# A change to a kernel

A Trainium2 kernel in raw Bass. Each change is traced through the code before it is run; then its result is given, and at the end why.

## The inputs

From the reference program:

~~~python
D_MODEL = 1024
BATCH = 1
SEQ = 1024
DEPTH = 1
DEC_BATCH = 8
DEC_SEQ = 4
PAST_LEN = 1024
PAGE_SIZE = 128
N_HEADS = 8
HEAD_DIM = 64
KV_HEADS = 4
ATT_WIDTH = N_HEADS * HEAD_DIM
IDX_HEADS = 8
IDX_DIM = 64
TOPK_MAX = 256
Q_BLOCK = 128
HG_HEADS = 4
HG_KDIM = 128
HG_VDIM = 128
HG_KWIDTH = HG_HEADS * HG_KDIM
HG_VWIDTH = HG_HEADS * HG_VDIM
HG_CHUNK = 64
D_FF = 2816
ROPE_THETA = 10000.0
NORM_EPS = 1e-6
_SEGMENTS = (ATT_WIDTH, KV_HEADS * HEAD_DIM, KV_HEADS * HEAD_DIM,
             IDX_HEADS * IDX_DIM, IDX_DIM, IDX_HEADS,
             HG_KWIDTH, HG_KWIDTH, HG_VWIDTH, HG_VWIDTH,
             D_MODEL, D_MODEL)
IN_COLS = sum(_SEGMENTS)
kernel_name = 'hybrid_dsa_hgrn2_macaron_step'
F32 = jnp.float32
~~~

The reference program's inputs, by name, type and shape:

~~~text
x_prompt: float32 [1, 1024, 1024]
x_sample: float32 [8, 4, 1024]
cache_k: float32 [1, 80, 128, 4, 64]
cache_v: float32 [1, 80, 128, 4, 64]
cache_idx_k: float32 [1, 80, 128, 64]
state_hgrn: float32 [1, 8, 4, 128, 128]
page_table: int32 [8, 8]
hg_lower_bound: float32 [2, 512]
ffn1_norm: float32 [1, 1024]
ffn1_w_gate: float32 [1, 1024, 2816]
ffn1_w_up: float32 [1, 1024, 2816]
ffn1_w_down: float32 [1, 2816, 1024]
mix_norm: float32 [1, 1024]
w_in: float32 [1, 1024, 5704]
q_norm: float32 [1, 64]
k_norm: float32 [1, 64]
hg_norm: float32 [1, 128]
w_branch_attn: float32 [1, 512, 1024]
w_branch_hgrn: float32 [1, 512, 1024]
w_out: float32 [1, 1024, 1024]
ffn2_norm: float32 [1, 1024]
ffn2_w_gate: float32 [1, 1024, 2816]
ffn2_w_up: float32 [1, 1024, 2816]
ffn2_w_down: float32 [1, 2816, 1024]
~~~

## The kernel

This version passes the check below. Parts that the changes do not touch are left out, as marked.

~~~python
import math
from contextlib import ExitStack
import numpy as np
import concourse.bass as bass
from concourse import mybir
from concourse.bass import DynSlice
F32 = mybir.dt.float32
F32R = mybir.dt.float32r
I32 = mybir.dt.int32
ACT = mybir.ActivationFunctionType
ALU = mybir.AluOpType
AX = mybir.AxisListType
P = 128
# ... lines 14 to 16 left out
TILES = SEQ // P
TT = TILES + 1
DB, DT = 8, 4
NS = DB * DT
T = SEQ + NS
CH = 352
NCH = T // CH
TP = 1152
CHW = 384
# ... lines 26 to 41 left out
        for sem in self.cleared:
# ... lines 43 to 46 left out
    def sb(self, name, shape, dt=F32, side=None, align=32):
        return self.stack.enter_context(self.nc.sbuf_tensor(f"{self.tag}_{name}", shape, dt, side=side, align_bytes=align))
    def ps(self, name, shape, dt=F32):
        return self.stack.enter_context(self.nc.psum_tensor(f"{self.tag}_{name}", shape, dt))
    def sem(self, name):
        self.sems.append(self.nc.alloc_semaphore(name=f"{self.tag}_{name}"))
        return self.sems[-1]
# ... lines 54 to 56 left out
        for sem in Scope.retired:
# ... lines 58 to 64 left out
    for _ in range(count):
        nc.tensor.matmul(out, ident[:, :], ident[:, :], start=True, stop=True)
RAW = 3
# ... lines 68 to 84 left out
def feed_forward(nc, tag, xT, hhi, hlo, gain, w_gate, w_up, w_down, ident, ones, x_in=None, gain_row=None, next_gain=None,
# ... lines 86 to 90 left out
    with Scope(nc, tag) as s:
# ... lines 92 to 102 left out
        room = s.sb("room", [P, (KD + 1 if given else 12) * CHW])
# ... lines 104 to 139 left out
        if y_out is not None:
            row_stored = [s.sem(f"row_stored{n}") for n in range(2)]
            low_turned, high_turned = s.sem("low_turned"), s.sem("high_turned")
# ... lines 143 to 162 left out
        def _(sp):
            def load(i, u, wait=True):
                if wait:
                    sp.wait_ge(w_lo_done, 6 * i + u - RAW + 1)
                if u < 4:
                    src = gate_or_up(w_gate, w_up, i, u)
                    dst = raw[:, u % RAW, :].rearrange("p (k f) -> p k f", k=KD)
                else:
                    src = wd[DynSlice(2 * i + u - 4, 1)].rearrange("a p n -> (a p) n")
                    dst = raw[:, u % RAW, :]
                sp.dma_start(dst, src).then_inc(raw_loaded[u % RAW], 16)
# ... lines 174 to 252 left out
        def _(act):
# ... lines 254 to 265 left out
            def keep_x_low(n):
                act.wait_ge(x_turned, 2 * n + 1)
                nc.scalar.activation(xT[:, 0:HALF, tokens(n)], dn[:, 0, :].rearrange("p (a b) -> p a b", b=P)[:, :, 0:width(n)],
                                     ACT.Copy).then_inc(x_low_kept, 1)
            def keep_y_hi(n):
                for h in range(2):
                    act.wait_ge(y_turned, 2 * n + h + 1)
                    nc.scalar.activation(hhi[:, h * HALF:(h + 1) * HALF, tokens(n)], dn[:, 2 + h, :].rearrange(
                        "p (a b) -> p a b", b=P)[:, :, 0:width(n)], ACT.Copy).then_inc(y_hi_kept, 1)
# ... lines 275 to 291 left out
            def h_hi(e, which=(0, 1)):
# ... lines 293 to 295 left out
                for h in which:
                    act.wait_ge(scaled, 2 * (e - E0) + h + 1)
                    k = slice(h * HALF, (h + 1) * HALF)
                    nc.scalar.activation(hhi[:, k, cols(c)], full[:, k, 0:size(c)], ACT.Copy).then_inc(h_hi_done, 1)
            def hi(i, u):
# ... lines 301 to 306 left out
                nc.scalar.activation(whi[:, u, :], raw[:, u % RAW, :], ACT.Copy).then_inc(w_hi_done, 1)
# ... lines 308 to 388 left out
            if y_out is not None:
                for n in range(TT):
                    act.wait_ge(high_turned, n + 1)
# ... lines 392 to 396 left out
        def _(dve):
            steps = [0]
            def done(ins):
                ins.then_inc(step, 1)
                steps[0] += 1
                dve.wait_ge(step, steps[0])
# ... lines 403 to 572 left out
            if y_out is not None:
                n = 0
                for c in range(NCH):
                    for k in range(KD):
                        add_down(LAST, c * KD + k)
                        if c and k == 1 or c == NCH - 1 and k == KD - 1:
                            while n < tiles_within(c - 1 if k == 1 else c):
                                dve.wait_ge(low_turned, n + 1)
# ... lines 581 to 586 left out
        def _(pe):
# ... lines 588 to 607 left out
            def turn_back(n):
                pe.wait_ge(down_added, added_through(next(c for c in range(NCH) if n < tiles_within(c))))
                w = width(n)
                for h in range(2):
# ... lines 612 to 618 left out
                    m.then_inc((low_turned, high_turned)[h], 1)
# ... lines 620 to 726 left out
HD = 64
HEADS, KV = 8, 4
CW = 256
SROW = P - NS
CHUNKS = [("v", 768, 0), ("q", 0, 0), ("hv", 2632, 0), ("q", 256, 2), ("hv", 2888, CW), ("k", 512, 0), ("qi", 1024, 0),
# ... lines 732 to 745 left out
        self.room = scope.sb("hand", [P, RAW, UNIT], side="right")
# ... lines 747 to 756 left out
def token_projections(nc, hhi, hlo, w_in, q_gain, k_gain, cos, sin, ident, qT_d, kT_d, qiT_d, kiT_d, wi_d, hv_d,
# ... lines 758 to 762 left out
    with Scope(nc, "tok") as s:
# ... lines 764 to 783 left out
        turned = s.ps("turned", [P, 2, 4, P])
# ... lines 785 to 819 left out
        def _(sp):
# ... lines 821 to 830 left out
            def store_stage(m):
                c = STEPS[m][0]
                sp.wait_ge(kept_done, count(turns, m + 1))
                dst = {"q": qT_d, "k": kT_d, "qi": qiT_d, "qk": qiT_d}[kind(m)]
                b, at = CHUNKS[c][2], stage_of(c) % 2
                sp.dma_start(dst[b:b + 2].rearrange("b p t -> p b t"), stage[:, at, :, :]).then_inc(stage_stored[at], 16)
# ... lines 837 to 840 left out
            for dst, src in ((gains[:, 0, :], q_gain.partition_broadcast(P)), (gains[:, 1, :], k_gain.partition_broadcast(P)),
                             (cs[:, :, :], cos), (sn[:, :, :], sin)):
                sp.dma_start(dst, src).then_inc(tables_in, 16)
# ... lines 844 to 848 left out
            for m in range(M):
# ... lines 850 to 864 left out
                if kind(m) == "k":
                    dst = k_prompt[at] if n < TILES else k_sample
                    sp.dma_start(dst, o).then_inc(out_stored[m % 4], 16)
                elif kind(m) == "v":
                    dst = v_prompt[at] if n < TILES else v_sample
                    sp.dma_start(dst, o).then_inc(out_stored[m % 4], 16)
                elif kind(m) == "hv":
                    dst = hv_d[n * P:n * P + (P if n < TILES else NS), CHUNKS[c][2]:CHUNKS[c][2] + CW]
                    sp.dma_start(dst, o).then_inc(out_stored[m % 4], 16)
                elif kind(m) == "qk":
                    sp.wait_ge(out_done, m + 1)
                    dst = ki_prompt[at] if n < TILES else ki_sample
                    sp.dma_start(dst, ki_out[rows, n % 2, 0:HD]).then_inc(ki_stored[n % 2], 16)
                    dst = wi_d[n * P:n * P + (P if n < TILES else NS)]
                    sp.dma_start(dst, ki_out[rows, n % 2, 2 * HD:2 * HD + HEADS]).then_inc(ki_stored[n % 2], 16)
# ... lines 880 to 932 left out
        def _(act):
            def hi(c):
                to = weights(whi, c)
                act.wait_ge(w_loaded[c % 2], 16 * ((c + 1) // 2))
                if kind_of(c) == "qk":
                    act.wait_ge(w_loaded[(c + 1) % 2], 16 * (c // 2 + 1))
                    act.wait_ge(proj_done, max(STEPS.index((x, TT - 1)) for x in (c - 2, c - 3)) + 1)
                    nc.scalar.activation(to[:, :, CW:QK], raw[(c + 1) % 2][:, :, 0:KI_COLS], ACT.Copy)
                elif c >= WS:
                    act.wait_ge(proj_done, STEPS.index((c - WS, TT - 1)) + 1)
                nc.scalar.activation(to[:, :, 0:CW], raw[c % 2], ACT.Copy).then_inc(w_hi_done, 1)
# ... lines 944 to 960 left out
            for x in range(2):
                k = slice(x * KD // 2, (x + 1) * KD // 2)
                nc.scalar.activation(whi[:, 0, k, :], hand.first[:, k, :], ACT.Copy).then_inc(first_hi, 1)
            for m in range(M):
# ... lines 965 to 970 left out
                nc.scalar.activation(taken[:, m % 4, :], proj[:, m % 4, 0:CW], ACT.Copy).then_inc(take_done, 1)
# ... lines 972 to 982 left out
        def _(dve):
            steps = [0]
            def done(ins):
                ins.then_inc(step, 1)
                steps[0] += 1
                dve.wait_ge(step, steps[0])
# ... lines 989 to 1003 left out
            for m in range(M):
# ... lines 1005 to 1032 left out
                elif kind(m) == "qk":
# ... lines 1034 to 1042 left out
                    nc.vector.tensor_scalar(ki_out[:, n % 2, 2 * HD:2 * HD + HEADS], ki_in[:, slot, HD:KI_COLS],
                                            float(HEADS) ** -0.5, None, ALU.mult).then_inc(out_done, 1)
# ... lines 1045 to 1059 left out
PADB = P + DT
# ... lines 1061 to 1078 left out
def index_scores(nc, scores, qiT_d, kiT_d, wi_d, pages, pages_in, same_token, new_floor, ident, first, weights):
    with Scope(nc, "idx") as s:
        q_raw = s.sb("q_raw", [P, HEADS, P])
        q_both = s.sb("q_both", [P, 2, HEADS, P], F32R)
# ... lines 1083 to 1085 left out
        w = s.sb("w", [P, TILES, HEADS])
# ... lines 1087 to 1093 left out
        k_raw, wide = relu_room[:, 0:T], relu_room[:, T:T + DB * PADB]
# ... lines 1095 to 1098 left out
        turned = s.ps("turned", [P, 2, 512])
# ... lines 1100 to 1113 left out
        steps = [(t, h) for t in range(2, TILES) for h in range(HEADS)]
# ... lines 1115 to 1122 left out
        def _(sp):
            sp.dma_start(q_new[:, :, :], qiT_d[:, :, SEQ:T].rearrange("b p t -> p b t")).then_inc(q_new_in, 16)
            sp.dma_start(k_raw, kiT_d[0]).then_inc(kiT_in, 16)
# ... lines 1126 to 1132 left out
            for t in range(2, TILES):
                if t >= 3:
                    sp.wait_ge(q_lo_done, t - 2)
                for half in range(2):
                    for e in range(2):
                        sp.dma_start(q_raw[half * HD:(half + 1) * HD, :, :].rearrange("p (b e) t -> p e b t", e=2)[:, e],
# ... lines 1139 to 1141 left out
        def _(pool):
            s.clear_retired(pool)
            pool.wait_ge(k_hi_done, 1)
            nc.gpsimd.tensor_tensor(k_lo[:, :], k_raw, k_hi[:, :], ALU.subtract).then_inc(k_lo_done, 1)
# ... lines 1146 to 1152 left out
            for t in range(2, TILES):
                if t + 2 < TILES:
                    split_lo(pool, t + 2)
                pool.wait_ge(head_added, HEADS * (t - 1))
# ... lines 1157 to 1160 left out
        def _(pe):
            def turn(b):
# ... lines 1163 to 1166 left out
                for x in range(2):
                    for g in range(4):
                        for half in range(2):
                            last = nc.tensor.matmul(turned[half * HD:(half + 1) * HD, x, g * PS:(g + 1) * PS],
                                                    pages[:, PAGES * b + 4 * x + g, :], ident[:, :], start=True, stop=True)
                    last.then_inc(page_turned, 1)
            def by_halves(out, q, b, k_high, k_low):
                terms = ((wide_hi, k_high), (wide_hi, k_low), (wide_lo, k_high))
                for n, (query, key) in enumerate(terms):
                    for half in range(2):
                        r = slice(half * HD, (half + 1) * HD)
                        last = nc.tensor.matmul(out(half), query[r, q], key(r), start=(b == 0 and n == 0),
# ... lines 1179 to 1184 left out
            for b in range(DB):
# ... lines 1186 to 1190 left out
                for x in range(2):
                    cols = slice(x * 512, (x + 1) * 512)
                    by_halves(lambda half: big[:, (3 * half + x) * 512:(3 * half + x + 1) * 512], q, b,
                              lambda r: past_hi[r, b % 2, cols], lambda r: past_lo[r, b % 2, cols])
                cols = slice(SEQ + DT * b, SEQ + DT * (b + 1))
                last = by_halves(lambda half: big[:, (3 * half + 2) * 512:(3 * half + 2) * 512 + DT], q, b,
                                 lambda r: k_hi[r, cols], lambda r: k_lo[r, cols])
                last.then_inc(seq_scored, 1)
            idle_products(nc, turned[:, 0, 0:P], ident, 16)
# ... lines 1200 to 1206 left out
            for a, (t, h) in enumerate(steps):
# ... lines 1208 to 1221 left out
            idle_products(nc, turned[:, 0, 0:P], ident, 28)
        def split_hi(t):
            nc.scalar.wait_ge(q_in, 64 * (t - 1))
            if t >= 4:
                nc.scalar.wait_ge(head_scored, HEADS * (t - 3))
            nc.scalar.activation(q_both[:, t % 2, :, :], q_raw[:, :, :], ACT.Copy).then_inc(q_hi_done, 1)
        @block.scalar
        def _(act):
            act.wait_ge(kiT_in, 16)
            nc.scalar.activation(k_hi[:, :], k_raw, ACT.Copy).then_inc(k_hi_done, 1)
            act.wait_ge(spread_done, 1)
            nc.scalar.activation(wide_hi[:, :], wide, ACT.Copy).then_inc(wide_hi_done, 1)
            for b in range(DB):
                for x in range(2):
# ... lines 1236 to 1239 left out
                    nc.scalar.activation(past_hi[:, b % 2, cols], turned[:, x, :], ACT.Copy).then_inc(past_hi_done, 1)
                if b in (3, 4):
                    act.wait_ge(first.loaded[b - 3], 16)
                    nc.scalar.activation(first.whi[:, b - 3, :], first.raw[:, b - 3, :], ACT.Copy).then_inc(first.hi_done, 1)
# ... lines 1244 to 1246 left out
            for half in range(2):
                nc.scalar.activation(relus[:, half, 0:SW], big[:, half * 1536:half * 1536 + SW], ACT.Relu,
                                     scale=HD ** -0.5).then_inc(sample_relu, 1)
            for a, (t, h) in enumerate(steps):
# ... lines 1251 to 1264 left out
        def _(dve):
# ... lines 1266 to 1273 left out
            for b in range(DB):
                for x in range(2):
                    cols = slice(x * 512, (x + 1) * 512)
                    dve.wait_ge(past_hi_done, 2 * b + x + 1)
                    nc.vector.tensor_tensor(past_lo[:, b % 2, cols], turned[:, x, :], past_hi[:, b % 2, cols],
# ... lines 1279 to 1292 left out
            for a, (t, h) in enumerate(steps):
# ... lines 1294 to 1302 left out
SECTIONS = [("silu", 1608, 2, 0), ("silu", 3144, 2, 4), ("forget", 2120, 2, 8), ("gate", 3656, 8, 16)]
FEATS = 32
def select_keys_and_project(nc, scores, masks, hhi, hlo, w_in, feat_d, table, pages, pages_in, cache_k, first):
    with Scope(nc, "sel") as s:
# ... lines 1307 to 1325 left out
        pairs_before = [sum(x[2] for x in SECTIONS[:n]) for n in range(len(SECTIONS) + 1)]
        stored_per = {"silu": 1, "forget": 2, "gate": 1}
        stored_before = [sum(x[2] * stored_per[x[0]] for x in SECTIONS[:n]) for n in range(len(SECTIONS) + 1)]
        def sections(engine, body, peel_last=False):
            for n, (_, _, pairs, _) in enumerate(SECTIONS):
# ... lines 1331 to 1335 left out
                with engine.Fori(begin, end) as i:
                    body(n, i, i + pairs_before[n], False)
            if peel_last:
                body(len(SECTIONS) - 1, end, end + pairs_before[-2], False, True)
# ... lines 1340 to 1381 left out
        def _(act):
            def hi(u, pair):
                act.wait_ge(w_loaded[u], 16 * pair + 16)
                nc.scalar.activation(whi[:, u, :], raw[:, u, :], ACT.Copy).then_inc(w_hi_done, 1)
            def body(n, i, pair, at_first, last=False):
                kind, _, _, at = SECTIONS[n]
                for u in range(2):
                    if not at_first:
                        stored = stored_before[n] + stored_per[kind] * i
                        act.wait_ge(stage_stored[u], 16 * stored)
# ... lines 1392 to 1412 left out
        def _(dve):
            steps = [0]
# ... lines 1415 to 1423 left out
            def done(ins, at=None):
                ins.then_inc(step, 1)
                steps[0] += 1
                dve.wait_ge(step, steps[0] if at is None else at)
# ... lines 1428 to 1432 left out
            done(nc.vector.tensor_tensor(thr[:, :], flip[:, :], bit[:, 0:1].broadcast_to([P, SLABS]), ALU.bitwise_xor))
            base, per = steps[0], 3
            with dve.Fori(0, 31) as r:
                at = [per * r + (base + 1 + n) for n in range(per)]
                done(nc.vector.tensor_tensor(ahead[:, :], thr[:, :], bit[:, DynSlice(r + 1, 1)].broadcast_to([P, SLABS]),
                                             ALU.bitwise_xor), at[0])
                count_all(r + 1)
                done(nc.vector.scalar_tensor_tensor(drop[:, :], count[:, :], TOPK - 0.5,
                                                    bitf[:, DynSlice(r, 1)].broadcast_to([P, SLABS]), ALU.is_lt, ALU.mult), at[1])
                done(nc.vector.tensor_tensor(thr[:, :], ahead[:, :], drop[:, :], ALU.bitwise_xor), at[2])
            steps[0] = base + per * 31
# ... lines 1444 to 1454 left out
def attention(nc, mixed_d, masks, pages, first_pages_in, table, qT_d, kT_d, v_prompt, v_sample, cache_k, cache_v, causal, own,
              ident, values_in):
    SP_PAGES = 5
    PAGE_SHARES = 4
    LAST_SHARE = 16
    with Scope(nc, "att") as s:
        tile_out = s.sb("tile_out", [P, 2, 4, P])
# ... lines 1462 to 1464 left out
        q_raw = s.sb("q_raw", [P, HEADS, P])
        q_both = s.sb("q_both", [P, 2, HEADS, P], F32R)
# ... lines 1467 to 1473 left out
        past = s.sb("past", [P, 2, 2, PAST])
        logits = s.sb("logits", [P, 2, SW])
        probs_room = s.sb("probs", [P, 3 * SW])
# ... lines 1477 to 1491 stand in the diff
        loaded = {n: s.sem(f"{n}_in") for n in names}
        pages_in = [s.sem(f"pages_in{n}") for n in range(SLOTS)]
        zeroed, spread_done = s.sem("zeroed"), s.sem("spread_done")
# ... lines 1495 to 1497 left out
        s_share, s_new, s_out, s_kept = s.sem("s_share"), s.sem("s_new"), s.sem("s_out"), s.sem("s_kept")
        new_turned, new_kept = s.sem("new_turned"), s.sem("new_kept")
        scored, masked, top_done, bias_done, exp_done = (s.sem("scored"), s.sem("masked"), s.sem("top_done"),
# ... lines 1501 to 1514 stand in the diff
            return (a + 2) % 3
        SCALE = HD ** -0.5
        out_ps = big[:, 4 * 512:5 * 512]
# ... lines 1518 to 1524 stand in the diff
                engine.dma_start(pages[:, PAGES * (b % SLOTS) + g, :], cache[DynSlice(page, 1)].rearrange("a s d -> (a s) d")
                                 ).then_inc(sems[b % SLOTS], 16)
        out_steps = [HEADS * (i + 1) + 4 if i else LAST_SHARE + 2 for i in range(TILES)]
# ... lines 1528 to 1535 left out
        def _(pool):
            s.clear_retired(pool)
            def split_q(i):
                pool.wait_ge(q_in, 32 * i + 32)
                if i >= 2:
                    pool.wait_ge(scored, HEADS * (i - 1))
# ... lines 1542 to 1545 left out
                pool.wait_ge(lo_done, i + 3)
            for G in range(2):
                pool.wait_ge(loaded[f"k{G}"], 32)
                hi, lo = k_hi[:, 2 * G:2 * G + 2, :], k_lo[:, 2 * G:2 * G + 2, :]
# ... lines 1550 to 1560 stand in the diff
                                ("k_new", k_new[:, :, :], kT_d[:, :, SEQ:T].rearrange("b p t -> p b t"))):
                sp.dma_start(dst, src).then_inc(loaded[n], 16)
            def load_q(i):
                t = tile(i)
                if i:
                    sp.wait_ge(lo_done, i + 2)
                for half in range(2):
                    sp.dma_start(q_raw[half * HD:(half + 1) * HD, :, :],
                                 qT_d[:, :, t * P:(t + 1) * P].rearrange("b (e p) t -> p (b e) t", e=2)).then_inc(q_in, 16)
            def store(i):
                t = tile(i)
                sp.wait_ge(out_kept, i + 1)
                sp.dma_start(mixed_d[0:4, :, t * P:(t + 1) * P].rearrange("b p t -> p b t"), tile_out[:, i % 2, :, :]
                             ).then_inc(stored[i % 2], 16)
            for G in range(2):
                for half in range(2):
                    sp.dma_start(k_raw[G][half * HD:(half + 1) * HD],
                                 kT_d[G, :, 0:SEQ].rearrange("(e p) t -> p e t", e=2)).then_inc(loaded[f"k{G}"], 16)
            load_q(0)
# ... lines 1580 to 1593 stand in the diff
                    sp.dma_start(mixed_d[0:4, :, SEQ:T].rearrange("b p t -> p b t"), new_out[:, :, :]).then_inc(new_stored, 16)
            store(TILES - 2)
            store(TILES - 1)
            for n in range(2):
                sp.wait_ge(stored[n], 16 * TILES // 2)
            sp.wait_ge(new_stored, 16)
        @block.tensor
        def _(pe):
            def turn(b):
# ... lines 1603 to 1606 left out
                for f in range(4):
# ... lines 1608 to 1610 left out
                    for g in range(4):
                        last = nc.tensor.transpose(turned[:, x, g * PS:(g + 1) * PS],
# ... lines 1613 to 1634 left out
            def score(a):
                i, h = steps[a]
# ... lines 1637 to 1649 left out
            idle_products(nc, turned[:, 0, 0:P], ident, 22)
# ... lines 1651 to 1653 left out
            for f in range(4):
# ... lines 1655 to 1657 left out
                for g in range(4):
                    last = nc.tensor.transpose(turned[:, x, g * P:(g + 1) * P],
                                               probs[:, G, (4 * x + g) * PS:(4 * x + g + 1) * PS], ident[:, :])
                last.then_inc(page_turned, 1)
            pe.wait_ge(s_new, 2)
            for G in range(2):
                last = nc.tensor.transpose(out_ps[0:NS, G * P:(G + 1) * P],
# ... lines 1665 to 1676 left out
            def mix_pages(share):
                b, share = divmod(share, PAGE_SHARES)
                if share == 0:
                    pe.wait_ge(pages_in[b % SLOTS], 16 * (PAGES * (DB // SLOTS - 1) + SP_PAGES * (b // SLOTS + 1)))
                    pe.wait_ge(values_in[b % SLOTS], 16 * (PAGES - SP_PAGES) * (b // SLOTS + 1))
                lo = share * 2 * PAGES // PAGE_SHARES
# ... lines 1683 to 1689 left out
                                                pages[:, PAGES * (b % SLOTS) + n, kv * HD:(kv + 1) * HD],
                                                p[:, :, DT * b:DT * (b + 1)], start=False,
                                                stop=(b == DB - 1 and G == 1 and n == PAGES - 1))
                if share == PAGE_SHARES - 1:
# ... lines 1694 to 1744 stand in the diff
            for b in range(DB):
                for G in range(2):
                    act.wait_ge(page_turned, 4 * b + 2 * G + 2)
                    if b >= 2:
                        act.wait_ge(seq_scored, b - 1)
                    nc.scalar.activation(past[:, b % 2, G, 512:1024], turned[:, 1, :], ACT.Copy).then_inc(high_kept, 1)
                if b + SLOTS < DB:
                    load_pages(act, cache_k, b + SLOTS, pages_in, range(SP_PAGES, PAGES))
            def exps(a):
                i, h = steps[a]
                n = (tile(i) + 1) * P
# ... lines 1756 to 1763 stand in the diff
                                     scale=SCALE, accum_out=mass[:, (i + 1) % 2, h:h + 1]).then_inc(exp_done, 1)
            act.wait_ge(lo_done, 2)
            for G in range(2):
                act.wait_ge(s_bias, G + 1)
                nc.scalar.activation(probs[:, G, :], logits[:, G, :], ACT.Exp, bias=bias[:, G:G + 1], scale=SCALE,
                                     accum_out=mass[:, 0, G:G + 1]).then_inc(s_exp, 1)
            exps(0)
            for G in range(2):
                act.wait_ge(page_turned, 4 * DB + 2 * G + 2)
                nc.scalar.activation(s_probsT[:, G, 4:8, :].rearrange("p a b -> p (a b)"), turned[:, 1, :], ACT.Copy
                                     ).then_inc(high_kept, 1)
            act.wait_ge(s_new, 2)
# ... lines 1776 to 1788 stand in the diff
                    for G in range(2):
# ... lines 1790 to 1802 stand in the diff
            dve.wait_ge(zeroed, 1)
            dve.wait_ge(loaded["q_new"], 16)
            nc.vector.tensor_copy(spread(wide[:, :]), q_new[:, :, :].rearrange("p h (b j) -> p b h j", j=DT)
                                  ).then_inc(spread_done, 1)
            for b in range(DB):
                for G in range(2):
# ... lines 1809 to 1811 left out
                    nc.vector.tensor_copy(past[:, b % 2, G, 0:512], turned[:, 0, :]).then_inc(low_kept, 1)
# ... lines 1813 to 1819 left out
            for G in range(2):
                dve.wait_ge(s_exp, G + 1)
                nc.vector.reciprocal(share[:, G:G + 1], mass[:, 0, G:G + 1]).then_inc(s_share, 1)
                dve.wait_ge(s_share, G + 1)
                nc.vector.tensor_scalar(probs[:, G, :], probs[:, G, :], share[:, G:G + 1], None, ALU.mult).then_inc(s_norm, 1)
                dve.wait_ge(s_norm, G + 1)
                nc.vector.tensor_tensor(new_probs[:, G, :, :], own_sb[:, :, :],
                                        probs[:, G, PAST:SW].unsqueeze(1).broadcast_to([P, DB, DT]), ALU.mult
                                        ).then_inc(s_new, 1)
            def masked_scores(a):
                i, h = steps[a]
# ... lines 1831 to 1835 left out
                else:
                    dve.wait_ge(exp_done, a - 1)
# ... lines 1838 to 1846 left out
            for G in range(2):
                dve.wait_ge(page_turned, 4 * DB + 2 * G + 1)
                nc.vector.tensor_copy(s_probsT[:, G, 0:4, :].rearrange("p a b -> p (a b)"), turned[:, 0, :]
                                      ).then_inc(low_kept, 1)
            dve.wait_ge(new_turned, 1)
# ... lines 1852 to 1881 stand in the diff
LATE = NL - 2
UW = SEQ // 2 + NS
def recurrence(nc, mixed_d, feat_d, hv_d, state_in, state_prompt, state_sample, bound, hg_gain, resets, level_masks,
# ... lines 1885 to 1887 left out
    with Scope(nc, "hg") as s:
        f = s.sb("f", [P, T])
        G = s.sb("G", [P, T])
# ... lines 1891 to 1926 left out
        turned = s.ps("turned", [P, 512])
        kd_ps, st_ps = turned[:, 0:P], turned[:, P:2 * P]
# ... lines 1929 to 1969 left out
        def heads(engine, unit):
# ... lines 1971 to 1985 left out
        def tile(n):
            return slice(n * P, (n + 1) * P) if n < TILES else slice(SEQ, T)
        def half(x, n, late):
# ... lines 1989 to 2007 left out
        def _(sp):
            sp.dma_start(lb_in[:, :, :], bound).then_inc(bound_in, 16)
            def feat(b, h, u, dst, sem):
                sp.dma_start(dst[:, COLS[u]], feat_d[DynSlice(b + h, 1)][:, :, COLS[u]].rearrange("a p t -> (a p) t")
# ... lines 2012 to 2019 left out
            def load_q(h, u):
                wait(sp, pairs_done, halves_through(h - 1, CHUNKS_OF[u][-1]))
                feat(0, h, u, q, q_loaded)
# ... lines 2023 to 2047 left out
            load_q(0, 0)
# ... lines 2049 to 2053 left out
            load_q(0, 1)
            load_gate(0, 0)
            def unit(h, u, after, before, beyond):
# ... lines 2057 to 2070 left out
                if beyond:
                    load_f(*beyond)
                    load_k(*beyond)
                    load_q(*beyond)
# ... lines 2075 to 2092 left out
        def _(pool):
# ... lines 2094 to 2114 left out
            for n in range(1, LATE + 1):
                last = nc.gpsimd.memset(half(kL[:, n - 1, 0:span(n, 1).stop], n, 1), 0.0)
# ... lines 2117 to 2121 left out
            heads(pool, unit)
# ... lines 2123 to 2128 left out
        def _(act):
# ... lines 2130 to 2140 left out
            def scaled_keys(h, u):
                wait(act, pairs_done, halves_through(h - 1, CHUNKS_OF[u][-1]))
                nc.scalar.activation(kL[:, LATE, COLS[u]], k_in[:, COLS[u]], ACT.Copy, scale=omlb[:, DynSlice(h, 1)]
# ... lines 2144 to 2152 left out
            def decays(h, u, passes):
                U = 2 * h + u
                lo = COLS[u].start
                for n in passes:
# ... lines 2157 to 2173 left out
                    else:
                        k = half(kL[:, n - 1, span(n, u)], n, 0)
# ... lines 2176 to 2196 left out
            def keep_kd(h, n):
# ... lines 2198 to 2204 left out
                nc.scalar.activation(kdT[0:w, n % 2, :], kd_ps[0:w, 0:P], ACT.Copy).then_inc(kdT_ready, 1)
            def keep_o(h, n):
                w = P if n < TILES else NS
                act.wait_ge(o_done, TT * h + n + 1)
                nc.scalar.activation(oT[:, tile(n)], o_ps[:, 0:w], ACT.Copy).then_inc(o_kept, 1)
# ... lines 2210 to 2254 left out
        def _(dve):
# ... lines 2256 to 2283 left out
            def distances(h, u, passes):
                U = 2 * h + u
                lo = COLS[u].start
                for n in passes:
                    if n == 0:
# ... lines 2289 to 2292 left out
                        if u:
                            wait(dve, kd_turned, chunks_through(h - 1, u))
                            ends = G[:, SEQ:T].rearrange("p (n b) -> p n b", b=DT)[:, :, DT - 1:DT]
                            nc.vector.tensor_tensor(kd[:, SEQ:T].rearrange("p (n b) -> p n b", b=DT),
                                                    kk[:, SEQ:T].rearrange("p (n b) -> p n b", b=DT),
                                                    ends.broadcast_to([P, DB, DT]), ALU.add)
                        starts = G[:, lo:lo + SEQ // 2].rearrange("p (c t) -> p c t", t=P)[:, :, HD - 1]
                        last = nc.vector.tensor_scalar(middle[:, u, :], starts, -1.0, None, ALU.mult)
                    else:
# ... lines 2302 to 2304 left out
                        at = at.broadcast_to([P, (x.stop - x.start) // (2 * b), b])
                        wait(dve, qL_ready, (NL - 1) * U)
                        nc.vector.tensor_tensor(blocks(decay[:, n - 1, within(n, u)], n), half(G[:, x], n, 1), at, ALU.subtract)
# ... lines 2308 to 2585 left out
        for G in range(2):
# ... lines 2587 to 2589 left out
def merge(nc, xT, x_in, mixed_d, feat_d, w_attn, w_hgrn, w_out, raw, w_loaded, ident, ones, end, w_gate, w_up, end_gain):
    RING = 3
    with Scope(nc, "merge") as s:
# ... lines 2593 to 2603 left out
        SQUARES = 2 * RING
# ... lines 2605 to 2610 left out
        out_ps = s.ps("out_ps", [P, 4, 512])
# ... lines 2612 to 2699 left out
        def _(act):
            def hi(u):
                nc.scalar.activation(whi[:, u, :], raw[:, u, :], ACT.Copy).then_inc(w_hi_done, 1)
            def square(m):
                for c in range(NCH):
# ... lines 2705 to 2708 left out
                    dst = squares[:, n % SQUARES, :] if m else square_sums[:, c * CH:(c + 1) * CH]
                    nc.scalar.activation(dst, xT[:, m, c * CH:(c + 1) * CH], ACT.Square).then_inc(squared, 1)
# ... lines 2711 to 2715 left out
            def end_hi(u):
                act.wait_ge(end.loaded, 16 * u + 16)
                nc.scalar.activation(end.whi[:, u, :], end_raw, ACT.Copy).then_inc(end.w_hi_done, 1)
            for n, (c, j) in enumerate(parts):
                act.wait_ge(branch_in[n % RING], 16 * (n // RING) + 16)
                nc.scalar.activation(part_of(bhi, c, j), branch[:, n % RING, :, :], ACT.Copy).then_inc(b_hi_done, 1)
# ... lines 2722 to 2750 left out
        def _(dve):
# ... lines 2752 to 2771 left out
            def add(i, u, c):
# ... lines 2773 to 2775 left out
                nc.vector.tensor_tensor(x, x, out_ps[:, y % 3, 0:CH], ALU.add).then_inc(out_added, 1)
            def last_add(n):
                dve.wait_ge(out_done, 18 + n + 1)
                x = xT[:, KD - 2 + n % 2, n // 2 * CH:(n // 2 + 1) * CH]
                nc.vector.tensor_tensor(x, x, out_ps[:, n % 3, 0:CH], ALU.add).then_inc(out_added, 1)
# ... lines 2781 to 2898 left out
def build(nc, a, o):
# ... lines 2900 to 2907 left out
    with Scope(nc, "core") as s:
        ident = s.sb("ident", [P, P])
# ... lines 2910 to 2914 left out
        with Scope(nc, "front") as front:
# ... lines 2916 to 2924 left out
            with Scope(nc, "proj") as proj:
# ... lines 2926 to 2937 left out
                mix = Scope(nc, "mix").__enter__()
# ... lines 2939 to 2971 left out
def shape_tables():
    half = HD // 2
# ... lines 2974 to 3018 left out
~~~

## The check

Each version is built for the chip and then run in the instruction-level simulator with its race detector on. The run must end, and the outputs must be finite and agree with the reference within bounds. A version can fail by a data race, a semaphore race, a deadlock, NaN or inf, wrong values, a read of memory that it has not written, or a refusal by the build. The simulator fills memory that was never written with NaN and refuses most reads of bytes that still belong to an earlier tile.

## Change 1, to the kernel above

~~~diff
--- before.py
+++ after.py
@@ -1477,15 +1477,15 @@
         probs = probs_room[:, :].rearrange("p (n k) -> p n k", n=3)
         new_probs = s.sb("new_probs", [P, 2, DB, DT])
         s_probsT = s.sb("s_probsT", [P, 2, PAGES, P])
-        probsT = s.sb("probsT", [P, 2, TILES, P])
+        probsT = s.sb("probsT", [P, 4, TILES, P])
         new_probsT = s.sb("new_probsT", [NS, 2, P])
-        k_raw = [probsT[:, :, :, :].rearrange("p a b c -> p a (b c)"),
+        k_raw = [probsT[:, 0:2, :, :].rearrange("p a b c -> p a (b c)"),
                  probs_room[:, 0:2 * SEQ].rearrange("p (e t) -> p e t", e=2)]
         top = s.sb("top", [P, 2])
         bias = s.sb("bias", [P, 2])
         mass = s.sb("mass", [P, 2, HEADS])
         share = s.sb("share", [P, HEADS])
-        heads = s.sb("heads", [P, HEADS * HD])
+        share_wide = s.sb("share_wide", [P, HEADS * HD])
         big = s.ps("big", [P, 6 * 512])
         turned = s.ps("turned", [P, 2, 512])
         names = ("q_new", "k_new", "k0", "k1", "v", "v_new", "causal", "own")
@@ -1501,14 +1501,20 @@
                                                          s.sem("bias_done"), s.sem("exp_done"))
         low_turned, high_turned, low_ready, high_ready = (s.sem("low_turned"), s.sem("high_turned"), s.sem("low_ready"),
                                                           s.sem("high_ready"))
-        mixed, share_done, heads_done, out_turned, out_kept = (s.sem("mixed"), s.sem("share_done"), s.sem("heads_done"),
-                                                               s.sem("out_turned"), s.sem("out_kept"))
+        mixed, share_done, share_spread, heads_done, share_turned, out_kept = (
+            s.sem("mixed"), s.sem("share_done"), s.sem("share_spread"), s.sem("heads_done"), s.sem("share_turned"),
+            s.sem("out_kept"))
         stored = [s.sem(f"stored{n}") for n in range(2)]
         new_stored = s.sem("new_stored")
         q_in = s.sem("q_in")
         hi_done, lo_done = s.sem("hi_done"), s.sem("lo_done")
         block = s.block()
-        steps = [(i, h) for i in range(TILES) for h in range(HEADS)]
+        steps = [(i, 4 * G + 2 * g + r) for i in range(TILES) for G in range(2) for r in range(2) for g in range(2)]
+        PAIR = HEADS // 2
+        def pairs_before(a):
+            return a // 2
+        def low_tiles(t):
+            return (t + 2) // 2
         def tile(i):
             return TILES - 1 - i
         def room(a):
@@ -1518,7 +1524,7 @@
         back_ps = big[:, 5 * 512:6 * 512]
         s_out_ps = big[:, 5 * 512:5 * 512 + 4 * NS].rearrange("p (G c) -> p G c", G=2)
         def high_before(a):
-            return sum(1 for i, _ in steps[:a] if tile(i) >= 4)
+            return sum(1 for i, _ in steps[:a] if tile(i) >= 1)
         def load_pages(engine, cache, b, sems, which):
             for g in which:
                 page = engine.value_load(table[0:1, PAGES * b + g:PAGES * b + g + 1], min_val=0, max_val=N_POOL - 1)
@@ -1550,11 +1556,23 @@
                 nc.gpsimd.tensor_copy(hi, k_raw[G]).then_inc(hi_done, 1)
                 pool.wait_ge(hi_done, G + 1)
                 nc.gpsimd.tensor_tensor(lo, k_raw[G], hi, ALU.subtract).then_inc(lo_done, 1)
+            def spread_share(i):
+                pool.wait_ge(share_done, i + 1)
+                if i:
+                    pool.wait_ge(share_turned, i)
+                half = HEADS * HD // 2
+                for G in range(2):
+                    dst = share_wide[:, G * half:(G + 1) * half].rearrange("p (r g d) -> p r g d", r=2, g=2)
+                    src = share[:, 4 * G:4 * G + 4].rearrange("p (g r) -> p r g", g=2).unsqueeze(3)
+                    nc.gpsimd.tensor_copy(dst, src.broadcast_to([P, 2, 2, HD])).then_inc(share_spread, 1)
             split_q(0)
             split_q(1)
             load_values(pool, range(SP_PAGES, PAGES), values_in)
             for i in range(2, TILES):
                 split_q(i)
+                spread_share(i - 2)
+            spread_share(TILES - 2)
+            spread_share(TILES - 1)
         @block.sync
         def _(sp):
             for n, dst, src in (("q_new", q_new[:, :, :], qT_d[:, :, SEQ:T].rearrange("b p t -> p b t")),
@@ -1580,14 +1598,17 @@
             for b in range(SLOTS, DB):
                 sp.wait_ge(page_turned, 4 * (b - SLOTS + 1))
                 load_pages(sp, cache_k, b, pages_in, range(SP_PAGES))
+                if b == DB - 2:
+                    load_q(1)
             for n, dst, src in (("v", v[:, :, :], v_prompt.rearrange("(n p) d -> p n d", p=P)),
                                 ("v_new", v_new[:, :], v_sample), ("own", own_sb[:, :, :], own),
                                 ("causal", causal_sb[:, :], causal)):
                 sp.dma_start(dst, src).then_inc(loaded[n], 16)
-            load_q(1)
+            load_q(2)
             load_values(sp, range(SP_PAGES), pages_in)
             for i in range(2, TILES):
-                load_q(i)
+                if i + 1 < TILES:
+                    load_q(i + 1)
                 store(i - 2)
                 if i == 3:
                     sp.wait_ge(s_kept, 2)
@@ -1694,51 +1715,67 @@
                     last.then_inc(s_out, 1)
             def turn_probs(a):
                 t = tile(steps[a][0])
+                m = low_tiles(t)
                 pe.wait_ge(exp_done, a + 1)
-                for x in range(1 if t < 4 else 2):
-                    if x == 0 and a:
-                        pe.wait_ge(low_ready, a)
-                    if x == 1 and high_before(a):
+                if a:
+                    pe.wait_ge(low_ready, a)
+                for j in range(m):
+                    last = nc.tensor.transpose(turned[:, 0, j * P:(j + 1) * P], probs[:, room(a), j * P:(j + 1) * P], ident[:, :])
+                last.then_inc(low_turned, 1)
+                if t:
+                    if a:
                         pe.wait_ge(high_ready, high_before(a))
-                    for j in range(4 * x, min(4 * x + 4, t + 1)):
-                        last = nc.tensor.transpose(turned[:, x, (j - 4 * x) * P:(j - 4 * x + 1) * P],
+                    for j in range(m, t + 1):
+                        last = nc.tensor.transpose(turned[:, 1, (j - m) * P:(j - m + 1) * P],
                                                    probs[:, room(a), j * P:(j + 1) * P], ident[:, :])
-                    last.then_inc((low_turned, high_turned)[x], 1)
-            def mix(a):
+                    last.then_inc(high_turned, 1)
+            def mix_low(a):
                 i, h = steps[a]
-                t = tile(i)
-                if a == 0:
+                if a == 1:
                     pe.wait_ge(loaded["v"], 16)
-                if h == 0 and i:
-                    pe.wait_ge(heads_done, 2 * i)
+                if a % HEADS == 1 and i:
+                    pe.wait_ge(heads_done, i)
                 pe.wait_ge(low_ready, a + 1)
-                if t >= 4:
-                    pe.wait_ge(high_ready, high_before(a + 1))
-                for j in range(t + 1):
-                    last = nc.tensor.matmul(out_ps[:, h * HD:(h + 1) * HD], probsT[:, a % 2, j, :],
-                                            v[:, j, h // 2 * HD:(h // 2 + 1) * HD], start=(j == 0), stop=(j == t))
-                last.then_inc(mixed, 1)
-            def turn_out(i):
-                pe.wait_ge(heads_done, 2 * i + 2)
+                last = mix_tiles(a, range(low_tiles(tile(i))))
+                if tile(i) == 0:
+                    last.then_inc(mixed, 1)
+            def mix_high(a):
+                t = tile(steps[a][0])
+                pe.wait_ge(high_ready, high_before(a + 1))
+                mix_tiles(a, range(low_tiles(t), t + 1)).then_inc(mixed, 1)
+            def mix_tiles(a, tiles):
+                t = tile(steps[a][0])
+                n = a % HEADS // 2
+                G = n // 2
+                for j in tiles:
+                    for g in range(2):
+                        last = nc.tensor.matmul(out_ps[g * HD:(g + 1) * HD, n * P:(n + 1) * P],
+                                                v[:, j, (2 * G + g) * HD:(2 * G + g + 1) * HD], probsT[:, (a - 1 + g) % 4, j, :],
+                                                start=(j == 0), stop=(j == t))
+                return last
+            def turn_share(i):
+                pe.wait_ge(share_spread, 2 * i + 2)
                 if i:
                     pe.wait_ge(out_kept, i)
                 else:
                     pe.wait_ge(s_kept, 2)
                 for n in range(4):
-                    last = nc.tensor.transpose(back_ps[:, n * P:(n + 1) * P], heads[:, n * P:(n + 1) * P], ident[:, :])
-                last.then_inc(out_turned, 1)
+                    last = nc.tensor.transpose(back_ps[:, n * P:(n + 1) * P], share_wide[:, n * P:(n + 1) * P], ident[:, :])
+                last.then_inc(share_turned, 1)
             for a in range(len(steps) + 5):
                 if 2 <= a < len(steps):
                     score(a)
-                if 2 <= a <= len(steps) + 1:
-                    turn_probs(a - 2)
-                if 3 <= a <= len(steps) + 2:
-                    mix(a - 3)
+                if 5 <= a <= len(steps) + 3 and a % 2 == 1:
+                    mix_low(a - 4)
+                if 6 <= a <= len(steps) + 4 and a % 2 == 0 and tile(steps[a - 5][0]):
+                    mix_high(a - 5)
                 if 1 <= a <= LAST_SHARE:
                     for x in range(DB * PAGE_SHARES // LAST_SHARE):
                         mix_pages((a - 1) * (DB * PAGE_SHARES // LAST_SHARE) + x)
+                if 2 <= a <= len(steps) + 1:
+                    turn_probs(a - 2)
                 if a in out_steps:
-                    turn_out(out_steps.index(a))
+                    turn_share(out_steps.index(a))
         @block.scalar
         def _(act):
             act.wait_ge(spread_done, 1)
@@ -1756,8 +1793,7 @@
                 act.wait_ge(bias_done, a + 1)
                 if a >= 3:
                     act.wait_ge(low_turned, a - 2)
-                    if high_before(a - 2):
-                        act.wait_ge(high_turned, high_before(a - 2))
+                    act.wait_ge(high_turned, high_before(a - 2))
                 if h == 0 and i >= 2:
                     act.wait_ge(share_done, i - 1)
                 nc.scalar.activation(probs[:, room(a), 0:n], logits[:, a % 2, 0:n], ACT.Exp, bias=bias[:, a % 2:a % 2 + 1],
@@ -1776,13 +1812,21 @@
             for a in range(len(steps) + 5):
                 if 0 < a < len(steps):
                     exps(a)
-                if 2 <= a <= len(steps) + 1 and tile(steps[a - 2][0]) >= 4:
+                if a >= 12 and (a - 4) % HEADS == 0:
+                    i = (a - 4) // HEADS - 1
+                    act.wait_ge(mixed, PAIR * (i + 1))
+                    if i >= 2:
+                        act.wait_ge(stored[i % 2], 16 * (i // 2))
+                    nc.scalar.activation(tile_out[:, i % 2, :, :], out_ps.rearrange("p (a b) -> p a b", b=P), ACT.Copy
+                                         ).then_inc(heads_done, 1)
+                if 2 <= a <= len(steps) + 1 and tile(steps[a - 2][0]) >= 1:
                     t = tile(steps[a - 2][0])
+                    m = low_tiles(t)
                     act.wait_ge(high_turned, high_before(a - 1))
-                    if a >= 4:
-                        act.wait_ge(mixed, a - 3)
-                    nc.scalar.activation(probsT[:, a % 2, 4:t + 1, :],
-                                         turned[:, 1, 0:(t - 3) * P].rearrange("p (a b) -> p a b", b=P), ACT.Copy
+                    if a >= 6:
+                        act.wait_ge(mixed, pairs_before(a - 6) + 1)
+                    nc.scalar.activation(probsT[:, (a - 2) % 4, m:t + 1, :],
+                                         turned[:, 1, 0:(t + 1 - m) * P].rearrange("p (a b) -> p a b", b=P), ACT.Copy
                                          ).then_inc(high_ready, 1)
                 if a == LAST_SHARE + 1:
                     act.wait_ge(s_out, DB)
@@ -1790,13 +1834,6 @@
                         nc.scalar.activation(new_out[:, 2 * G:2 * G + 2, :],
                                              s_out_ps[:, G, :].rearrange("p (r t) -> p r t", t=NS), ACT.Copy
                                              ).then_inc(s_kept, 1)
-                if a in out_steps:
-                    i = out_steps.index(a)
-                    act.wait_ge(out_turned, i + 1)
-                    if i >= 2:
-                        act.wait_ge(stored[i % 2], 16 * (i // 2))
-                    nc.scalar.activation(tile_out[:, i % 2, :, :], back_ps.rearrange("p (a b) -> p a b", b=P), ACT.Copy
-                                         ).then_inc(out_kept, 1)
         @block.vector
         def _(dve):
             nc.vector.memset(wide[:, :], 0.0).then_inc(zeroed, 1)
@@ -1852,30 +1889,27 @@
             nc.vector.tensor_copy(new_probsT[:, :, :].rearrange("p a b -> p (a b)"), out_ps[0:NS, 0:2 * P]
                                   ).then_inc(new_kept, 1)
             for a in range(len(steps) + 5):
-                if a >= 11 and (a - 3) % HEADS == 0:
-                    i = (a - 3) // HEADS - 1
+                if a >= 10 and (a - 2) % HEADS == 0:
+                    i = (a - 2) // HEADS - 1
+                    dve.wait_ge(exp_done, HEADS * (i + 1))
                     if i:
-                        dve.wait_ge(heads_done, 2 * i)
+                        dve.wait_ge(share_spread, 2 * i)
                     nc.vector.reciprocal(share[:, :], mass[:, (i + 1) % 2, :]).then_inc(share_done, 1)
-                    dve.wait_ge(share_done, i + 1)
-                    dve.wait_ge(mixed, HEADS * (i + 1))
-                    if i:
-                        dve.wait_ge(out_turned, i)
-                    half = HEADS * HD // 2
-                    for G in range(2):
-                        src = out_ps[:, G * half:(G + 1) * half].rearrange("p (g r d) -> p g r d", g=2, r=2)
-                        dst = heads[:, G * half:(G + 1) * half].rearrange("p (r g d) -> p g r d", g=2, r=2)
-                        w = share[:, 4 * G:4 * G + 4].rearrange("p (g r) -> p g r", g=2).unsqueeze(3)
-                        nc.vector.tensor_tensor(dst, src, w.broadcast_to([P, 2, 2, HD]), ALU.mult).then_inc(heads_done, 1)
                 if 0 < a < len(steps):
                     masked_scores(a)
                 if 2 <= a <= len(steps) + 1:
-                    n = min(tile(steps[a - 2][0]) + 1, 4)
+                    n = low_tiles(tile(steps[a - 2][0]))
                     dve.wait_ge(low_turned, a - 1)
-                    if a >= 4:
-                        dve.wait_ge(mixed, a - 3)
-                    nc.vector.tensor_copy(probsT[:, a % 2, 0:n, :],
+                    if a >= 6:
+                        dve.wait_ge(mixed, pairs_before(a - 6) + 1)
+                    nc.vector.tensor_copy(probsT[:, (a - 2) % 4, 0:n, :],
                                           turned[:, 0, 0:n * P].rearrange("p (a b) -> p a b", b=P)).then_inc(low_ready, 1)
+                if a - 1 in out_steps:
+                    i = out_steps.index(a - 1)
+                    dve.wait_ge(share_turned, i + 1)
+                    dve.wait_ge(heads_done, i + 1)
+                    whole = tile_out[:, i % 2, :, :].rearrange("p a b -> p (a b)")
+                    nc.vector.tensor_tensor(whole, whole, back_ps, ALU.mult).then_inc(out_kept, 1)
 HG = 4
 LEVELS = [64, 32, 16, 8, 4, 2, 1]
 NL = len(LEVELS) + 1
~~~

### Trace

1. The diff, hunk by hunk.
 - 1477: `probsT` goes from 2 to 4 slots, `k_raw[0]` takes slots 0:2, and `heads` becomes `share_wide` at the same size.
 - 1501: semaphores `share_spread` and `share_turned` are added and `out_turned` goes. `steps` is reordered; `PAIR`, `pairs_before` and `low_tiles` are new.
 - 1518: `high_before` counts tiles >= 1.
 - 1550: Pool gains `spread_share`.
 - 1580: SP issues `load_q` earlier.
 - 1694: PE mixes pairs into `out_ps` (bank 4 of `big`) with `v` stationary, and turns the shares into `back_ps` (bank 5).
 - 1756: the `exps` wait on `high_turned` loses its condition.
 - 1776 and 1790: Act copies `out_ps` to `tile_out` (`heads_done`); its old `out_kept` block goes.
 - 1852: DVE does the reciprocal, the low copies and the final multiply (`out_kept`).

2. Slots and space. `probsT` grows by 2*8*128*4 = 8192 bytes per partition, and the whole total cannot be formed because many declarations are left out. `k_raw[0]` aliases slots 0 and 1. Could a probability copy overwrite keys that Pool still reads? The first copies follow `low_turned`/`high_turned`, which follow `exp_done`, and Act passes `act.wait_ge(lo_done, 2)` before `exps(0)`. That closes it.

3. Step order. For one tile, `4 * G + 2 * g + r` gives heads 0, 2, 1, 3, 4, 6, 5, 7. Head 0 is still first, so `if h == 0 and i >= 2` still guards the mass slot. Pair n = `a % HEADS // 2` equals 2G+r, and kv head 2G+g equals h//2. The two halves at partitions 0 and 64 hold g = 0 and 1. The old `heads` layout was `(r g d)` within G, so the block order agrees with the old output.

4. Pair matmul. `out_ps[g * HD:(g + 1) * HD, n * P:(n + 1) * P]` has 64 partitions and 128 columns; the operands are `v[:, j, 64 cols]` and a 128x128 `probsT` slot. Does `start=(j == 0)` wipe an open group? The Trainium skill's PSUM page states that a first matmul clears the bits of the whole bank on the quadrants it writes. The g = 0 half uses quadrants 0-1 and g = 1 uses 2-3. At a=5 `mix_low(1)` opens pair 0; at a=6 `mix_high(1)` ends it; at a=7 `mix_low(3)` opens pair 1. Only finished groups lose bits, and their data stay. Closed.

5. `turned` banks. For t=7, m=4: tiles 0..3 low and 4..7 high. For t=1, one each; for t=0 only low. `turn_probs(a)` waits `low_ready, a` and `high_ready, high_before(a)`, so each bank's previous reader has finished. `high_before` runs to 56 and stays there for tile 0, matching 56 high increments. The first trip's older readers of `turned` are guarded in lines left out, so nothing is claimed on that point.

6. `probsT` reuse. The step a-2 copy goes to slot (a-2)%4 and waits `mixed >= pairs_before(a - 6) + 1`. At a=6 that is 1, the pair that used slot 0 at step 0. At a=35, step 29 was in pair 14 and the wait is 15. `mixed` rises once per pair: in `mix_high` for t >= 1, and in `mix_low` for t=0. Both copy engines use the same bound, so reuse closes.

7. `out_ps` evacuation. Act at a=12 waits `mixed` 4, which `mix_high(7)` gives at PE a=12. That needs `high_ready` 8, given by Act at a=9, so there is no cycle. PE `mix_low(9)` at a=13 waits `heads_done, 1`. The last trip is Act a=68: (68-4)%8 = 0, i=7, waiting `mixed` 32 from `mix_low(63)` at PE a=67. Present.

8. Shares. DVE's reciprocal runs at a=10, 18, ..., 66, so i=0..7, after `exp_done, HEADS * (i + 1)`. Pool copies after `share_done, i + 1`, SBUF to SBUF, legal for that engine. DVE overwrites `share` only after `share_spread, 2 * i`. Pool overwrites `share_wide` only after `share_turned, i`. Closed on both sides.

9. Query loads. `load_q(1)` waits `lo_done` 3, given by `split_q(0)`; `load_q(2)` waits 4, from `split_q(1)`, which has no `scored` wait. `load_q(3)` waits 5, from `split_q(2)` after `scored` 8. `q_raw` is reloaded only after its last split. `load_q(7)` stands after `store(3)`, which needs `out_kept` 4 from DVE a=37, well before score 56. No cycle there.

10. The final multiply. DVE multiplies `tile_out` in SBUF by `back_ps`, one PSUM input, after `share_turned, i + 1` and `heads_done, i + 1`. Does its trip count match the PE's? `out_steps` is unchanged: `HEADS * (i + 1) + 4 if i else LAST_SHARE + 2`, so 18, 20, 28, 36, 44, 52, 60, 68. PE calls `turn_share` under `if a in out_steps`, and its loop `range(len(steps) + 5)` with 64 steps runs a=0..68, so i=7 is turned at a=68. DVE has `if a - 1 in out_steps`, so it needs a=19, 21, 29, 37, 45, 53, 61 and 69.

11. The DVE loop line is context in the diff: `for a in range(len(steps) + 5):`, whose last a is 68. Then a-1 = 67, which is not in `out_steps`. The trip for i=7 does not exist, and the hunk runs on to `HG = 4`, so no tail after the loop supplies it.

12. The consequence. The diff removes Act's `.then_inc(out_kept, 1)`; the printed code's only remaining one is this multiply, which occurs seven times. PE's largest wait is `out_kept, 7` in `turn_share(7)`, which is met by the increment at DVE a=61. SP's `store(TILES - 1)` executes `sp.wait_ge(out_kept, i + 1)` with i=7, so it waits for 8 while the semaphore ends at 7. SP never reaches its final waits.

13. Weighing. Buffer reuse, banks and semaphore bounds close where their lines are printed; the space total stays open but adds only 8 KiB. The missing last DVE trip is certain on every schedule. The forecast is a hang: SP waits for ever on `out_kept` 8 before the last tile's store.

Verdict before the run: it deadlocks (chance of passing: 3 in 100).

### Result

The version deadlocked.

~~~text
DeadlockException: Deadlock detected!
simulate(): machine quiescent with 5 timeline(s) still parked — deadlock:
  The program has branches, so an instruction said to be still to come may never run.
  Core 0: SP is stuck at I-11850 (DMACopy, kernel.py:1591): att_out_kept (Sem110) is 7 and must be >= 8. Everything found on this core that adds to it has run; DVE I-14872 (TensorTensor, kernel.py:1912) is the last in program order.
  Core 0: PE is stuck at I-14906 (EventSemaphore, just before kernel.py:66): barrier_Pool_Activation_PE_DVE_SP_release (Sem97) is 0 and must be >= 1. PL I-14913 (EventSemaphore, just before kernel.py:58) would add 4, but comes 1 instruction after I-14912, where PL is stuck; 4 more instructions would add to it.
  Core 0: PL is stuck at I-14912 (EventSemaphore, just before kernel.py:58): barrier_Pool_Activation_PE_DVE_SP_gather (Sem96) is 3 and must be >= 4. SP I-14909 (Drain, just before kernel.py:2043) would add 1, but comes 3 instructions after I-11850, where SP is stuck; 16 more instructions would add to it.
  Core 0: ACT is stuck at I-14904 (EventSemaphore, just before kernel.py:2164): barrier_Pool_Activation_PE_DVE_SP_release (Sem97) is 0 and must be >= 1. PL I-14913 (EventSemaphore, just before kernel.py:58) would add 4, but comes 1 instruction after I-14912, where PL is stuck; 4 more instructions would add to it.
  ... the rest is left out
~~~

## Trying a fix

Steps 10 to 12 found it: DVE's loop lacks a=69, so SP's `store(TILES - 1)` finds `att_out_kept` (Sem110) at 7, needing 8. A repair must supply the eighth multiply; one more DVE trip does so without moving the earlier seven. No other printed loop shows this slip.

~~~diff
--- before.py
+++ after.py
@@ -1889,5 +1889,5 @@
             nc.vector.tensor_copy(new_probsT[:, :, :].rearrange("p a b -> p (a b)"), out_ps[0:NS, 0:2 * P]
                                   ).then_inc(new_kept, 1)
-            for a in range(len(steps) + 5):
+            for a in range(len(steps) + 6):
                 if a >= 10 and (a - 2) % HEADS == 0:
                     i = (a - 2) // HEADS - 1
~~~

At a=69 only `if a - 1 in out_steps` holds: 67 is not divisible by 8, and the other bounds end at 63 and 65. PE at a=68 supplies `share_turned` 8 and Act supplies `heads_done` 8, so `out_kept` reaches 8. No space or semaphore is added. The risk left is a race or wrong value that the hang hid; the head order and pair layout agree on paper, and the other engines already reached the end barrier. Chance of passing: 88 in 100.

The patched version passed the check.

The run confirms that the missing eighth increment of `out_kept` was the fault and that no second one lay behind the hang in the simulator; the patched version was not run on a chip. The patch cures the fault: it adds one multiply and no wait to the trips that ran before, and gives up no part of the change. The same multiply written once after DVE's loop would also serve; no run tried that.

## Why change 1 failed

The rule is in the code and the message: a wait on a semaphore that rises by 1 needs as many increments as it names. Before the change, Act's block raised `out_kept` under `if a in out_steps`, a guard whose last value lay inside the loop. A chip would be harmed too, since SP would wait for ever on a count that no instruction supplies.

The trace in hindsight. Steps 10 to 12 decided it, and they hold. The message confirms the waiting engine, the value and that nothing found on the core remains to raise it. Step 2 left the space total open; the build that was simulated settles that it fits. Step 5 rested nothing on the left-out guards of the first trip's older readers of `turned`. The pass of the patched version supports the conclusions of steps 3 to 9 in the simulator only.

To carry over. When a change moves the increment of a semaphore to a guard such as `a - 1 in out_steps`, check that the enclosing loop still reaches the last guarded trip, and count the increments against the largest wait on any engine.
